# A change to a kernel

A Trainium2 kernel in raw Bass. Each change is traced through the code before it is run; then its result is given, and at the end why.

## The inputs

From the reference program:

~~~python
D_MODEL = 1024
BATCH = 1
SEQ = 256
DEPTH = 2
DEC_BATCH = 8
DEC_SEQ = 1
PAST_LEN = 1024
PAGE_SIZE = 128
N_ATTN_LAYERS = (DEPTH + 1) // 2
N_SSM_LAYERS = DEPTH // 2
RMS_EPS = 1e-6
MLA_HEADS = 16
QK_NOPE = 64
QK_ROPE = 32
V_DIM = 64
Q_RANK = 384
KV_RANK = 256
MLA_IN = Q_RANK + KV_RANK + QK_ROPE
ROPE_THETA = 10000.0
ATTN_SCALE = (QK_NOPE + QK_ROPE) ** -0.5
Q_BLOCK = 128
D_INNER = 2 * D_MODEL
SSM_HEAD_DIM = 64
SSM_HEADS = D_INNER // SSM_HEAD_DIM
SSM_GROUPS = 4
D_STATE = 128
CONV_W = 4
CONV_DIM = D_INNER + 2 * SSM_GROUPS * D_STATE
SSM_IN = D_INNER + CONV_DIM + SSM_HEADS
SSD_CHUNK = 128
DT_MIN = 0.001
DT_MAX = 0.1
D_FF = 2816
N_EXPERTS = 8
TOP_K = 2
D_FF_EXPERT = 2816
kernel_name = 'hybrid_mla_mamba2_moe_adaln_step'
F32 = jnp.float32
~~~

The reference program's inputs, by name, type and shape:

~~~text
x_prompt: float32 [1, 256, 1024]
x_sample: float32 [8, 1, 1024]
c_prompt: float32 [1, 1024]
c_sample: float32 [8, 1024]
cache_kv_latent: float32 [1, 80, 128, 256]
cache_k_rope: float32 [1, 80, 128, 32]
page_table: int32 [8, 8]
state_ssm: float32 [1, 8, 32, 64, 128]
state_conv: float32 [1, 8, 3, 3072]
w_ada: float32 [2, 1024, 6144]
b_ada: float32 [2, 6144]
norm_mix_g: float32 [2, 1024]
norm_ffn_g: float32 [2, 1024]
norm_final_g: float32 [1024]
mla_w_in: float32 [1, 1024, 672]
mla_q_norm_g: float32 [1, 384]
mla_kv_norm_g: float32 [1, 256]
mla_w_qb: float32 [1, 384, 1536]
mla_w_kvb: float32 [1, 256, 2048]
mla_w_o: float32 [1, 1024, 1024]
ssm_w_in: float32 [1, 1024, 5152]
ssm_conv_w: float32 [1, 4, 3072]
ssm_conv_b: float32 [1, 3072]
ssm_dt_bias: float32 [1, 32]
ssm_a_log: float32 [1, 32]
ssm_d: float32 [1, 32]
ssm_norm_g: float32 [1, 2048]
ssm_w_out: float32 [1, 2048, 1024]
ffn_w_gate: float32 [1, 1024, 2816]
ffn_w_up: float32 [1, 1024, 2816]
ffn_w_down: float32 [1, 2816, 1024]
moe_w_router: float32 [1, 1024, 8]
moe_w_gate: float32 [1, 8, 1024, 2816]
moe_w_up: float32 [1, 8, 1024, 2816]
moe_w_down: float32 [1, 8, 2816, 1024]
~~~

## The kernel

This version passes the check below. Parts that the changes do not touch are left out, as marked.

~~~python
from contextlib import ExitStack
import concourse.bass as bass
from concourse import mybir
F32 = mybir.dt.float32
I32 = mybir.dt.int32
ALU = mybir.AluOpType
ACT = mybir.ActivationFunctionType
AX = mybir.AxisListType.X
ds = bass.ds
P = 128
D = 1024
DC = D // P
TP = 256
NB = 8
T = TP + NB
TOKS = [(0, 128), (128, 128), (256, NB)]
EPS = 1e-6
H = 16
NOPE, ROPE, VD = 64, 32, 64
QK = NOPE + ROPE
QR, KVR = 384, 256
QC, KC = QR // P, KVR // P
# ... lines 23 to 28 left out
HG = SH // SG
# ... lines 30 to 33 left out
NE = 8
# ... lines 35 to 86 left out
    before = len(range((t % MS + WOUT) % NS, MOE, NS)) if t % MS < NS else 0
# ... lines 88 to 91 left out
C_COS, C_SIN = 768, 768 + T
C_ROT = C_SIN + T
C_SMASK = C_ROT + ROPE
# ... lines 95 to 100 left out
C_ALL = C_SPARE + 2
# ... lines 102 to 112 left out
def build(nc, a, o):
# ... lines 114 to 118 left out
    bank = [ctx.enter_context(nc.psum_tensor(f"bank{i}", [P, 512], F32)) for i in range(8)]
    xT = sb("xT", [P, DC, T])
    hT = sb("hT", [P, DC, T])
    cst = sb("cst", [P, C_ALL])
    vec = sb("vec", [P, V_ALL])
    mod = sb("mod", [P, 2, 48, 9])
    gsc = sb("gsc", [P, DC, 9])
    rstd = sb("rstd", [P, T])
    rvar = sb("rvar", [P, T])
    small = sb("small", [P, DC, NB])
    eps = sb("eps", [P, 2])
    ring = sb("ring", [P, NS, SLOT])
    ident = cst[:, C_ID:C_ID + P]
    ones = cst[:, C_ONE:C_ONE + P]
    ca = ExitStack()
    scT = sb("scT", [P, DC, 32], c=ca)
    adaS = sb("adaS", [P, 2, 512], c=ca)
    c0 = ExitStack()
    cn = sb("cn", [9, D], c=c0)
    vn = sb("vn", [P, 3, P], c=c0)
    xn = sb("xn", [P, 3, D], c=c0)
    c0.close()
    c1 = ExitStack()
    wkvb = sb("wkvb", [P, KC, 2 * D], c=c1)
    latcache = sb("latcache", [P, 4, NPG, KVR + ROPE], c=c1)
    wqb = latcache[:, 0:2, :, :].rearrange("p a b c -> p (a b c)")[:, 0:QC * H * QK].rearrange(
        "p (k n) -> p k n", k=QC)
    projT = sb("projT", [P, QC + KC, T], c=c1)
    krT = sb("krT", [P, 2, T], c=c1)
    qk_all = sb("qk_all", [P, H * (T + TP) + NB], c=c1)
    qT = qk_all[:, 0:H * T].rearrange("p (h t) -> p h t", h=H)
    kT = qk_all[:, H * T:H * (T + TP)].rearrange("p (h t) -> p h t", h=H)
    latT = qk_all[:, 0:2 * KC * PAST].rearrange("p (u c t) -> p u c t", u=2, c=KC)
    ropeT = qk_all[:, 2 * KC * PAST:2 * KC * PAST + 2 * PAST].rearrange("p (u t) -> p u t", u=2)
    ps_cols = PAST + NB
    sampP = qk_all[:, 6 * PAST:6 * PAST + ps_cols]
    olatS = sampP[:, 0:512]
    sampPT = qk_all[:, 6 * PAST + ps_cols:6 * PAST + ps_cols + (NPG + 1) * P].rearrange(
        "p (g t) -> p g t", g=NPG + 1)
    vtok = sb("vtok", [P, 2, H * VD], c=c1)
    wkT = sb("wkT", [64, 2, KVR], c=c1)
    qlatT = sb("qlatT", [P, KC, NB, 32], c=c1)
    qpeT = sb("qpeT", [P, NB, 32], c=c1)
    olatT = sb("olatT", [P, KC, NB, H], c=c1)
    ltok = sb("ltok", [P, 3, KVR + ROPE], c=c1)
# ... lines 164 to 170 stand in the diff
    rinv = sb("rinv", [P, 2, 2], c=c1)
    s8 = sb("s8", [P, NB], c=c1)
    m3 = sb("m3", [P, 3], c=c1)
    m1 = sb("m1", [P, 1], c=c1)
    nm1 = sb("nm1", [P, 1], c=c1)
    ssum3 = sb("ssum3", [P, 3], c=c1)
    ssum1 = sb("ssum1", [P, 2], c=c1)
    pages = sb("pages", [1, NB * NPG], I32, c=c1)
    c1.close()
    ca.close()
    oT = hT
    c2 = ExitStack()
    actT = sb("actT", [P, FC, T], c=c2)
    sgate = sb("sgate", [P, 2, T], c=c2)
    gaterow = sb("gaterow", [9, D], c=c2)
    gate_d = nc.dram_tensor("gate_d", [9, D], F32, kind="Internal").ap()
    c2.close()
    c3 = ExitStack()
    wr = sb("wr", [P, DC, NE], c=c3)
    xcT = sb("xcT", [P, IC, T], c=c3)
    bcT = sb("bcT", [P, 2 * SG, T], c=c3)
    sz = sb("sz", [P, IC, T], c=c3)
    convbuf = sb("convbuf", [P, 4 * (3 + T) + 2 * TP], c=c3)
    raw = convbuf[:, 0:4 * (3 + T)].rearrange("p (u t) -> p u t", u=4)
    acc = convbuf[:, 4 * (3 + T):].rearrange("p (u t) -> p u t", u=2)
    coff = convbuf[:, 0:8 * P].rearrange("p (u q t) -> p u q t", u=2, q=4)
    ecum = convbuf[:, 8 * P:12 * P].rearrange("p (q t) -> p q t", q=4)
    stT = sb("stT", [P, CVC, NB, 3], c=c3)
    usbuf = sb("usbuf", [P, CVC, 3 + 3 * NB], c=c3)
    usv = usbuf[:, :, :].rearrange("p c t -> p (c t)")
    tail = usv[:, 0:CVC * (3 + NB)].rearrange("p (c t) -> p c t", c=CVC)
    usy = usv[:, CVC * (3 + NB):CVC * (3 + 2 * NB)].rearrange("p (c t) -> p c t", c=CVC)
    ust = usv[:, CVC * (3 + 2 * NB):].rearrange("p (c t) -> p c t", c=CVC)
    btok = usv[:, 0:2 * P].rearrange("p (t n) -> p t n", t=2)
    cbT = usv[:, 2 * P:4 * P].rearrange("p (t n) -> p t n", t=2)
    dtbuf = sb("dtbuf", [P, 3, T], c=c3)
    dtw, dta, dtb = (dtbuf[:, i, :] for i in range(3))
    hin = dtbuf[:, :, :].rearrange("p i t -> p (i t)")[:, 0:512]
    prod = sb("prod", [P, 2 * T], c=c3)
    dtT, dtA = prod[:, 0:T], prod[:, T:2 * T]
    uout = prod[:, 0:4 * SN].rearrange("p (q n) -> p q n", q=4)
    xbc = prod[:, 0:P].rearrange("p (c b) -> p c b", c=IC)
    hp_ = sb("hp_", [P, 4], c=c3)
    feat = sb("feat", [P, 7, P], c=c3)
    wtok = sb("wtok", [P, 9, SH], c=c3)
# ... lines 216 to 268 left out
    keys = sb("keys", [P, NE], c=c4)
# ... lines 270 to 309 left out
    names = """vecs_in tokens_moved pool_in cond_silu rows_turned rows_copied ada_added ada_copied ada_turned x_ready
      sq_ready ss_ready std_ready h_scaled h_ready yin_read rows_scaled in0_copied ltok_turned ltok_copied v_done v_copied
      q_done q_copied k_done k_copied wk_turned wk_copied q_rotated q_ready qlat_done s_done s_maxed s_exp p_ready
      pt_turned pt_copied o_done o_copied lat_turned lat_copied rope_turned rope_copied samp_scored samp_maxed
# ... lines 314 to 351 left out
    def rope_of(b):
        return latcache[:, b, :, KVR:KVR + ROPE] if b < 4 else adaS[:, :, :].rearrange("p u (v g r) -> p (u v) g r", v=2, g=NPG)[:, b - 4]
# ... lines 354 to 359 left out
    def squares(k, c):
        return projT[:, c % (QC + KC), :] if k == 1 else hT[:, c, :]
    block = ctx.enter_context(nc.Block())
    @block.sync
    def _(sp):
# ... lines 365 to 376 left out
        sp.dma_start(cst[:], a["consts"]).then_inc(s["start_in"], 16)
# ... lines 378 to 453 left out
    def _(g):
# ... lines 455 to 462 left out
        g.dma_start(wkvb[:], a["mla_w_kvb"][0].rearrange("(c p) n -> p c n", p=P)).then_inc(s["pool_in"], 16)
        g.dma_start(wqb, a["mla_w_qb"][0].rearrange("(c p) n -> p c n", p=P)).then_inc(s["pool_in"], 16)
        g.memset(qpeT[0:ROPE, :, H:32], 0.0).then_inc(s["zeroed"], 1)
        g.memset(qlatT[:, :, :, H:32], 0.0).then_inc(s["zeroed"], 1)
        for b in (0, 1, 2, 3, 6, 7):
# ... lines 468 to 472 left out
            if b == 3:
                g.wait_ge(s["o_done"], H)
# ... lines 475 to 584 left out
    def _(pe):
        mm = pe.matmul
# ... lines 587 to 591 left out
        def keep_clock(b_, n):
            for _ in range(n):
                mm(b_[:, :], ident, cst[:, 0:512], start=True, stop=True)
# ... lines 595 to 609 left out
        def ada_partials(n, b_, free):
            pe.wait_ge(s["ada_copied"], free)
            for u in range(2):
                tile_ready(n + u)
                for k in range(4):
                    rows = slice(32 * k, 32 * k + 32)
                    m = mm(b_[rows, :], scT[:, 4 * u + k, :], slot4(n + u)[:, k, :], start=u == 0, stop=u == 1, skip_group_check=True)
                    if k % 2:
                        m.then_inc(s["units"], 1)
        def ada_turn(u, out, copied):
            pe.wait_ge(s["ada_copied"], copied)
            for q in range(4):
                m = mm(out[q], adaS[:, u, q * P:(q + 1) * P], cst[:, C_SEL:C_SEL + 9], start=True, stop=True)
            m.then_inc(s["ada_turned"], 1)
        pe.wait_ge(s["cond_silu"], 1)
        for q in range(5):
            if q < 4:
                ada_partials(ADA0 + 2 * q, bank[4 + q % 2], 2 if q < 2 else q + 1)
                for c in (2 * q, 2 * q + 1):
                    square_sum(0, c)
            if q:
                ada_turn((q - 1) % 2, [bank[6][:, 36 * (q - 1) + 9 * c:36 * (q - 1) + 9 * c + 9] for c in range(4)], q + 2)
        def adar_turn(j):
            out = bank[7][:, TP + 36 * j:TP + 36 * (j + 1)] if j < 7 else bank[3][:, 0:36]
            ada_turn(j % 2, [out[:, 9 * c:9 * c + 9] for c in range(4)], 4 + j + 3)
        for m_ in range(6):
            n = IN0 + m_ // 2
            if m_ % 2 == 0:
                tile_ready(n)
            if m_ >= 4:
                pe.wait_ge(s["in0_copied"], m_ - 3)
            width = P if m_ < 5 else ROPE
            out = bank[m_ % 4][:, 0:T] if m_ < 5 else bank[m_ % 4][64:96, 0:T]
            for k in range(DC):
                if m_ == 0:
                    pe.wait_ge(s["h_ready"], k + 1)
                m = mm(out, slot8(n)[:, k, (m_ % 2) * P:(m_ % 2) * P + width], hT[:, k, :], start=k == 0, stop=k == DC - 1)
            m.then_inc(s["units"], 1)
        pe.wait_ge(s["in0_copied"], 6)
        mm(bank[4][64:96, 0:T], cst[64:96, C_ROT:C_ROT + ROPE], krT[64:96, 0, :], start=True, stop=True).then_inc(s["lora_products"], 1)
        pe.wait_ge(s["lora_scalar"], 1)
        for b_, c_, n_ in ((6, QC, KC), (5, 0, QC)):
            for k in range(n_):
                m = mm(bank[b_][:, 0:T], ones, hT[:, c_ + k, :], start=k == 0, stop=k == n_ - 1)
            m.then_inc(s["lora_products"], 1)
        pe.wait_ge(s["lora_vector"], 1)
        pe.wait_ge(s["pool_in"], 48)
        wv = wkvb[:, :, :].rearrange("p c (h x) -> p c h x", h=H)
        for n in range(4):
            t, half = n // 2, n % 2
            for k in range(KC):
                m = mm(bank[n][:, :], projT[:, QC + k, t * P:(t + 1) * P], wv[:, k, 8 * half:8 * half + 8, NOPE:],
                       start=k == 0, stop=k == KC - 1)
            m.then_inc(s["v_done"], 1)
        pe.wait_ge(s["lora_vector"], 3)
        for t, (t0, tn) in enumerate(TOKS):
            b_ = bank[4 + t]
            for k in range(KC):
                pe.transpose(b_[0:tn, k * P:(k + 1) * P], projT[:, QC + k, t0:t0 + tn], ident)
# ... lines 669 to 679 stand in the diff
                m = mm(bank[7][:, q0:q0 + NB], wkT[:, h % 2, c * P:(c + 1) * P], qT[0:NOPE, h, TP:T], start=True, stop=True)
            m.then_inc(s["qlat_done"], 1)
        for h in range(H):
            if h < 2:
                pe.wait_ge(s["v_copied"], 4)
            if h == 0:
                pe.wait_ge(s["ltok_copied"], 3)
            if h == 0:
                pe.wait_ge(s["lora_vector"], 2)
            if h >= 2:
                pe.wait_ge(s["q_copied"], h - 1)
# ... lines 691 to 701 stand in the diff
                m = pe.transpose(bank[6][0:NOPE, c * P:(c + 1) * P], wkvb[:, c, h * P:h * P + NOPE], ident)
            m.then_inc(s["wk_turned"], 1)
            if h >= 1:
                head_back(h - 1)
            if h % 2 == 0:
                if h:
                    adar_turn(h // 2 - 1)
                ada_partials(ADAR + h, bank[3], 4 + h // 2 + 2)
        head_back(H - 1)
        adar_turn(7)
        def scores(h):
            b_ = bank[4 + h % 2]
            if h == 0:
                pe.wait_ge(s["q_ready"], H + 1)
                pe.wait_ge(s["k_copied"], H)
            if h >= 2:
                pe.wait_ge(s["s_exp"], h - 1)
            mm(b_[:, 0:TP], qT[0:QK, h, P:TP], kT[0:QK, h, :], start=True, stop=False, skip_group_check=True)
            mm(b_[:, P:TP], ident, cst[:, C_CAUSAL:C_CAUSAL + P], start=False, stop=True, skip_group_check=True)
            mm(b_[:, TP:TP + P], qT[0:QK, h, 0:P], kT[0:QK, h, 0:P], start=True, stop=False, skip_group_check=True)
            mm(b_[:, TP:TP + P], ident, cst[:, C_CAUSAL:C_CAUSAL + P], start=False, stop=True, skip_group_check=True).then_inc(s["s_done"], 1)
        def turn_p(h):
            pe.wait_ge(s["p_ready"], h + 1)
            if h >= 1:
                pe.wait_ge(s["pt_copied"], h)
            else:
                pe.wait_ge(s["wk_copied"], H)
            b_ = bank[6]
# ... lines 730 to 744 stand in the diff
            ada_turn(p % 2, [bank[2][:, 36 * p + 9 * q:36 * p + 9 * q + 9] for q in range(4)], 12 + p + 3)
        for h in range(H):
            if h + 1 < H:
                scores(h + 1)
            for p in ada1_pairs(h):
                if p:
# ... lines 751 to 760 stand in the diff
        for g_ in range(2):
            for j in range(4):
                b = 4 * g_ + j
                pe.wait_ge(lat_ready[b], 16 * 2 * NPG)
                for n in range(4):
                    c, half, i = n // 2, n % 2, 4 * b + n
                    if i == 0:
                        pe.wait_ge(s["s_exp"], H)
                    if i >= 2:
                        pe.wait_ge(s["lat_copied"], i - 1)
                    if j == 0 and n < 2 and g_ == 1:
                        pe.wait_ge(s["samp_pt_copied"], 3)
                    for q in range(4):
                        m = pe.transpose(bank[4 + i % 2][:, q * P:(q + 1) * P],
                                         lat_of(b)[:, 4 * half + q, c * P:(c + 1) * P], ident)
                    m.then_inc(s["lat_turned"], 1)
                for half in range(2):
                    i = 2 * b + half
                    if i == 0:
                        pe.wait_ge(s["pt_copied"], H)
                    if i >= 2:
                        pe.wait_ge(s["rope_copied"], i - 1)
                    for q in range(4):
                        m = pe.transpose(bank[6 + half][0:ROPE, q * P:(q + 1) * P],
                                         rope_of(b)[:, 4 * half + q, :], ident)
                    m.then_inc(s["rope_turned"], 1)
                if j % 2 == 0:
                    continue
                pe.wait_ge(s["lat_copied"], 4 * b + 4)
                pe.wait_ge(s["rope_copied"], 2 * b + 2)
                if j == 1 and g_ == 1:
                    pe.wait_ge(s["samp_exp"], 3)
                for half in (2, 0, 1):
                    for c in range(KC + 1):
                        for jj in (j - 1, j):
                            b2 = 4 * g_ + jj
                            rows = slice(32 * jj, 32 * jj + 32)
                            out = bank[half][rows, 0:512] if half < 2 else bank[2][rows, 0:NB]
                            if c < KC:
                                keys = latT[:, b2 % 2, c, 512 * half:512 * half + 512] if half < 2 else projT[:, QC + c, TP:T]
                                mm(out, qlatT[:, c, b2, :], keys, start=c == 0, stop=False, skip_group_check=True)
                            else:
                                keys = ropeT[0:ROPE, b2 % 2, 512 * half:512 * half + 512] if half < 2 else krT[0:ROPE, 1, TP:T]
                                m = mm(out, qpeT[0:ROPE, b2, :], keys, start=False, stop=True, skip_group_check=True)
                    m.then_inc(s["samp_scored"], 1)
# ... lines 806 to 813 left out
            for pg in range(NPG + 1):
                if pg % 4 == 0:
                    pe.wait_ge(s["samp_pt_copied"], 3 * g_ + pg // 4 + 1)
                for j in range(4):
                    rows, out = slice(32 * j, 32 * j + 32), bank[3][32 * j:32 * j + 32, KVR * g_:KVR * (g_ + 1)]
                    if pg < NPG:
                        mm(out, sampPT[:, pg, rows], lat_of(4 * g_ + j)[:, pg, :], start=pg == 0, stop=False, skip_group_check=True)
                    else:
                        m = mm(out, sampPT[0:NB, pg, rows], ltok[0:NB, 2, 0:KVR], start=False, stop=True, skip_group_check=True)
# ... lines 823 to 830 left out
        for h in range(H):
            out = bank[7][(h % 2) * 64:(h % 2) * 64 + 64, (h // 2) * NB:(h // 2 + 1) * NB]
            for c in range(KC):
                m = mm(out, wkvb[:, c, h * P + NOPE:(h + 1) * P], olatT[:, c, :, h], start=c == 0, stop=c == KC - 1)
# ... lines 835 to 953 left out
        for g_ in range(SG):
# ... lines 955 to 965 left out
            for half in range(2):
                if half:
                    z_chunks(*Z_AMID[g_][0])
                for t in range(2):
# ... lines 970 to 975 left out
                    for q in range(4):
                        hh = HG * g_ + 4 * half + q
                        m = mm(bank[(6, 2)[t]][:, q * P:(q + 1) * P], ident[0:SH, hh:hh + 1].to_broadcast([SH, P]), feat[0:SH, 5 + t, :], start=True, stop=True)
# ... lines 979 to 993 left out
            for half in range(2):
# ... lines 995 to 997 left out
                for pair in range(2):
                    c0_ = pair * TP
                    parts = []
                    for q in (2 * pair, 2 * pair + 1):
                        hh = 4 * half + q
                        parts.append((q, slice(hh * SP_, (hh + 1) * SP_), slice((q % 2) * 64, (q % 2) * 64 + 64)))
                    for q, x0, rows in parts:
                        mm(b_[rows, c0_:c0_ + P], xdt[:, 0, x0], gseg[:, half, 0, q, :], start=True, stop=True, skip_group_check=True)
                    for q, x0, rows in parts:
                        mm(b_[rows, c0_ + P:c0_ + TP], xdt[:, 1, x0], gseg[:, half, 1, q, :], start=True, stop=False, skip_group_check=True)
                    for q, x0, rows in parts:
                        m = mm(b_[rows, c0_ + P:c0_ + TP], hin[:, x0], coff[:, half, q, :], start=False, stop=True, skip_group_check=True)
# ... lines 1010 to 1058 left out
        ux = cst[:, C_UX:C_UX + P]
# ... lines 1060 to 1084 left out
        def gather_light(r):
            pe.wait_ge(s["rows_gathered"], r * ROWS_IN + 16)
            mm(bank[2][:, 0:NE], ident, cst[:, 0:NE], start=True, stop=True)
# ... lines 1088 to 1107 left out
        def return_rows(n):
            for k, t in enumerate(RETURNS):
# ... lines 1110 to 1114 left out
                if k == 0:
                    pe.wait_ge(s["ye_ready"], 3 * n + 6)
                    mm(bank[6][:, 0:NE], ident, cst[:, 0:NE], start=True, stop=True)
                for half in range(2):
                    rows = slice(64 * half, 64 * half + 64)
                    mm(bank[2 * k + half][0:tn, :], home[rows, 1, t0:t0 + tn], yeL[rows, :], start=False, stop=True).then_inc(s["rows_returned"], 1)
        with pe.Fori(0, rounds) as r:
            for p in range(NP):
# ... lines 1123 to 1146 left out
                def light_gate_up(g):
# ... lines 1148 to 1150 left out
                    for b_, kind in enumerate(("gate", "up")):
                        for i in range(DC // rows):
                            w = weights("light", kind, g, i).rearrange("p k (u v f) -> p k v u f", v=2, f=P)
                            for kk in range(rows):
                                k = rows * i + kk
                                for v_ in range(2):
                                    m = mm(bank[2][64 * v_:64 * v_ + 64, 256 * b_:256 * b_ + width // 2], hg[:, k, CAPH:CAPS], w[:, kk, v_],
                                           start=k == 0, stop=k == DC - 1, skip_group_check=True)
# ... lines 1159 to 1182 left out
                def light_down(g):
# ... lines 1184 to 1186 left out
                    for i in range(GROUPS[g][1] // 256):
                        w = weights("light", "down", g, i)
                        for q in range(2):
                            for v_ in range(2):
                                m = mm(bank[6][64 * v_:64 * v_ + 64, :], turnL[:, i, 64 * q:64 * q + 64], w[:, q, 512 * v_:512 * (v_ + 1)],
                                       start=g == 0 and i == 0 and q == 0, stop=g == NG - 1 and q == 1, skip_group_check=True)
# ... lines 1193 to 1224 left out
        for t in range(10):
            pe.wait_ge(moe_ready[t], rounds * (16 * MT // MS) + moe_value(t))
            mm(bank[7][:, 0:NE], ident, cst[:, 0:NE], start=True, stop=True)
    @block.scalar
    def _(act):
        f = act.activation
        def square(k, c):
            if k == 1 and c >= QC + KC:
                act.wait_ge(s["ss_ready"], k * DC + c - (QC + KC) + 1)
# ... lines 1234 to 1241 left out
        def x_row(n):
            t, half = n // 2, n % 2
            tn = TOKS[t][1]
            act.wait_ge(s["rows_turned"], DC + n + 1 + 6 * (n >= 2))
            f(yout[0:tn, t, 512 * half:512 * (half + 1)], bank[2 + n % 2][0:tn, :], ACT.Copy).then_inc(s["rows_copied"], 1)
        def norm_act(k, layer, shift):
            f(eps[:, 1:2], eps[:, 0:1], ACT.Sqrt)
            for c in range(DC):
                if k:
                    act.wait_ge(s["x_ready"], (k - 1) * DC + c + 1)
                else:
                    act.wait_ge(s["rows_copied"], c + 1)
                square(k, c)
            deviation(k)
            if k == 3:
                for n in range(2):
                    x_row(n)
            shift_in(k, layer, shift)
        act.dma_start(cn[0:1, :], a["c_prompt"]).then_inc(s["start_in"], 16)
        act.dma_start(cn[1:9, :], a["c_sample"]).then_inc(s["start_in"], 16)
        act.dma_start(vn[0:96, 0, :], a["b_ada"].rearrange("l (r p) -> (l r) p", p=P)).then_inc(s["vecs_in"], 16)
        act.dma_start(vn[96:112, 0, :], a["norm_mix_g"].rearrange("l (r p) -> (l r) p", p=P)).then_inc(s["vecs_in"], 16)
        act.dma_start(vn[112:128, 0, :], a["norm_ffn_g"].rearrange("l (r p) -> (l r) p", p=P)).then_inc(s["vecs_in"], 16)
        act.dma_start(vn[0:96, 1, :], a["ssm_conv_w"][0].rearrange("k (r p) -> (k r) p", p=P)).then_inc(s["vecs_in"], 16)
        act.dma_start(vn[96:120, 1, :], a["ssm_conv_b"][0].rearrange("(r p) -> r p", p=P)).then_inc(s["vecs_in"], 16)
        act.dma_start(vn[120:128, 1, :], a["norm_final_g"].rearrange("(r p) -> r p", p=P)).then_inc(s["vecs_in"], 16)
        act.dma_start(vn[0:3, 2, :], a["mla_q_norm_g"][0].rearrange("(r p) -> r p", p=P)).then_inc(s["vecs_in"], 16)
        act.dma_start(vn[3:5, 2, :], a["mla_kv_norm_g"][0].rearrange("(r p) -> r p", p=P)).then_inc(s["vecs_in"], 16)
        act.dma_start(vn[5:21, 2, :], a["ssm_norm_g"][0].rearrange("(r p) -> r p", p=P)).then_inc(s["vecs_in"], 16)
        act.wait_ge(s["start_turned"], 1)
        act.wait_ge(s["zeroed"], 1)
        f(scT[:, :, 0:9], bank[4][:, 0:9 * DC].rearrange("p (c n) -> p c n", c=DC), ACT.Silu).then_inc(s["cond_silu"], 1)
        norm_act(0, 0, 0)
        for m in range(6):
            act.wait_ge(s["units"], unit(IN0 + m // 2, m % 2))
            if m < 5:
                f(projT[:, m, :], bank[m % 4][:, 0:T], ACT.Copy).then_inc(s["in0_copied"], 1)
            else:
                f(krT[64:96, 0, :], bank[m % 4][64:96, 0:T], ACT.Copy).then_inc(s["in0_copied"], 1)
        act.wait_ge(s["in0_copied"], 6)
        f(hT[:, 0:5, :], projT[:], ACT.Square).then_inc(s["lora_scalar"], 1)
        for i, (b_, width) in enumerate(((6, KVR), (5, QR))):
            act.wait_ge(s["lora_products"], 2 + i)
            f(hT[:, b_, :], bank[b_][:, 0:T], ACT.Sqrt, scale=1.0 / width, bias=eps[:, 0:1]).then_inc(s["lora_scalar"], 1)
        for n in range(4):
            act.wait_ge(s["v_done"], n + 1)
            f(vtok[:, n // 2, 512 * (n % 2):512 * (n % 2 + 1)], bank[n][:], ACT.Copy).then_inc(s["v_copied"], 1)
# ... lines 1289 to 1296 stand in the diff
            f(wkT[:, h % 2, :], bank[6][0:NOPE, 0:KVR], ACT.Copy).then_inc(s["wk_copied"], 1)
        def exps(h):
            act.wait_ge(s["s_maxed"], h + 1)
            if h >= 2:
                act.wait_ge(s["pt_turned"], h - 1)
            b_, u = bank[4 + h % 2], h % 2
            f(pbuf[:, u, 0:TP], b_[:, 0:TP], ACT.Exp, bias=nmx[:, u, 0:1], scale=SCALE, accum_out=psumv[:, u, 0:1])
            f(pbuf[:, u, TP:TP + P], b_[:, TP:TP + P], ACT.Exp, bias=nmx[:, u, 1:2], scale=SCALE,
              accum_out=psumv[:, u, 1:2]).then_inc(s["s_exp"], 1)
        exps(0)
        for h in range(H):
# ... lines 1308 to 1316 stand in the diff
                if b == 0:
                    act.wait_ge(s["s_done"], H)
                    act.wait_ge(s["o_done"], H)
                if b >= 2:
                    act.wait_ge(s["samp_scored"], 3 * (b // 2))
                for n in range(4):
                    c, half, i = n // 2, n % 2, 4 * b + n
                    act.wait_ge(s["lat_turned"], i + 1)
                    f(latT[:, b % 2, c, 512 * half:512 * (half + 1)], bank[4 + i % 2][:], ACT.Copy).then_inc(s["lat_copied"], 1)
            act.wait_ge(s["samp_maxed"], g_ + 1)
            if g_:
                act.wait_ge(s["samp_pt_turned"], 3)
            f(sampP[:, 0:512], bank[0][:], ACT.Exp, bias=nm1[:], scale=SCALE, accum_out=ssum3[:, 0:1]).then_inc(s["samp_exp"], 1)
            f(sampP[:, 512:1024], bank[1][:], ACT.Exp, bias=nm1[:], scale=SCALE, accum_out=ssum3[:, 1:2]).then_inc(s["samp_exp"], 1)
            f(sampP[:, PAST:PAST + NB], s8[:], ACT.Exp, bias=nm1[:], scale=SCALE, accum_out=ssum3[:, 2:3]).then_inc(s["samp_exp"], 1)
        norm_act(1, 0, 3)
        def gate_silu(q, j):
            act.wait_ge(s["units"], j * 4 + unit(GU, q))
            f(sgate[:, q, :], bank[q][:, 0:T], ACT.Silu).then_inc(s["gate_silu"], 1)
        gate_silu(0, 0)
        gate_silu(1, 0)
        with act.Fori(1, FC // 2) as j:
            for q in range(2):
                act.wait_ge(s["act_ready"], j * 2 + (q - 1))
                gate_silu(q, j)
        norm_act(2, 1, 0)
        def conv_silu(c):
            act.wait_ge(s["conv_summed"], c + 1)
            out = xcT[:, c, 0:TP] if c < IC else bcT[:, c - IC, 0:TP]
            f(out, acc[:, c % 2, :], ACT.Silu, bias=vec[:, V_CB + c:V_CB + c + 1]).then_inc(s["conv_silu"], 1)
        for c in range(CVC):
            act.wait_ge(s["units"], unit(XBC + c // 2, c % 2))
            if c == 0:
                act.wait_ge(s["zeroed"], 4)
            if c >= 4:
                act.wait_ge(s["conv_summed"], c - 3)
            f(raw[:, c % 4, 3:3 + T], bank[c % 4][:, 0:T], ACT.Copy).then_inc(s["conv_copied"], 1)
            if c:
                conv_silu(c - 1)
        conv_silu(CVC - 1)
        def z_act(n0, n1):
            for n in range(n0, n1):
                act.wait_ge(s["units"], unit(ZW + n // 2, n % 2))
                f(sz[:, n, :], bank[n % 2][:, 0:T], ACT.Silu).then_inc(s["z_silu"], 1)
        act.wait_ge(s["dt_vector"], 1)
        act.wait_ge(s["pool_in"], 128)
# ... lines 1363 to 1376 left out
        f(xtok, bank[2][:, 0:P], ACT.Copy).then_inc(s["xs_copied"], 1)
        act.wait_ge(s["out_done"], 112)
        for g_ in range(SG):
            for n in range(4 * g_, 4 * g_ + 4):
# ... lines 1381 to 1384 left out
                for q in range(4):
                    hh = HG * g_ + 4 * half + q
                    ins = f(dseg[:, n % 2, q, :], bank[(6, 2)[t]][:, q * P:(q + 1) * P], ACT.Relu, bias=wtok[:, 5 + t, hh:hh + 1], scale=-1.0)
# ... lines 1388 to 1399 left out
            f(hin, bank[7][:], ACT.Copy).then_inc(s["hin_copied"], 1)
# ... lines 1401 to 1403 left out
            f(hout, bank[3][:].rearrange("p (q n) -> p q n", q=4), ACT.Copy).then_inc(s["hlast_copied"], 1)
# ... lines 1405 to 1409 left out
            for c in range(4 * g_, 4 * g_ + 4):
                ins = f(sz[:, c, 0:TP], xcT[:, c, 0:TP], ACT.Copy, scale=vec[:, V_SNG + c:V_SNG + c + 1])
# ... lines 1412 to 1423 left out
        for n in range(6):
# ... lines 1425 to 1427 left out
            f(htok[0:tn, t, 512 * half:512 * (half + 1)], bank[n % 4][0:tn, :], ACT.Copy).then_inc(s["rows_copied"], 1)
# ... lines 1429 to 1432 left out
        def gathered(r, p):
            cap = CAPS if p else CAPH
            for i in range(4):
                act.wait_ge(s["gathered"], r * GATHERS + (4 * p + 1 + i + 1 if p else i + 1))
                f(hg[:, 2 * i:2 * i + 2, 0:cap], bank[i % 2][:, 0:2 * CAPS].rearrange("p (j t) -> p j t", j=2)[:, :, 0:cap],
                  ACT.Copy).then_inc(s["hg_ready"], 1)
        with act.Fori(0, rounds) as r:
            for p in range(NP):
# ... lines 1441 to 1444 left out
                for hg_, lg in moe_steps(p):
# ... lines 1446 to 1449 left out
                    if p == 0 and lg == 0:
                        act.wait_ge(s["gathered"], r * GATHERS + 5)
                        f(hg[:, :, CAPH:CAPS], bank[2][:, :].rearrange("p (c t) -> p c t", c=DC), ACT.Copy).then_inc(s["hg_ready"], 1)
# ... lines 1453 to 1458 left out
                    if hg_ is not None:
                        act.wait_ge(s["moe_turned"], n * (2 * NG) + (events.index(("heavy", hg_)) + 1))
                        f(turnH[:, 0:width // P, :], bank[3][:, 0:width].rearrange("p (q t) -> p q t", t=P), ACT.Copy).then_inc(s["moe_copied"], 1)
# ... lines 1462 to 1478 left out
    def _(v):
# ... lines 1480 to 1508 left out
                if c == 0:
                    v.wait_ge(s["dve_step"], steps[0])
                    v.tensor_tensor(hT[:, :, TP:T], hT[:, :, TP:T], mod[:, layer, shift * DC:(shift + 1) * DC, 1:9],
                                    ALU.add).then_inc(s["h_scaled"], 1)
        def residual(c, src, layer, gate, free, ready="x_ready", count=None):
            g0 = gate * DC + c
            v.scalar_tensor_tensor(out=xT[:, c, 0:TP], in0=src[:, 0:TP], scalar=mod[:, layer, g0, 0:1], in1=xT[:, c, 0:TP],
                                   op0=ALU.mult, op1=ALU.add)
            v.tensor_tensor(small[:, c, :], src[:, TP:T], mod[:, layer, g0, 1:9], ALU.mult).then_inc(s[free], 1)
            v.wait_ge(s[free], c + 1 if count is None else count)
            v.tensor_tensor(xT[:, c, TP:T], xT[:, c, TP:T], small[:, c, :], ALU.add).then_inc(s[ready], 1)
        for c in range(DC):
            v.wait_ge(s["rows_turned"], c + 1)
            v.tensor_copy(xT[:, c, :], bank[c % 4][:, 0:T]).then_inc(s["rows_copied"], 1)
        v.wait_ge(s["start_turned"], 2)
        v.tensor_copy(vec[:], bank[5][:, 0:V_ALL]).then_inc(s["ada_copied"], 2)
        def ada_add(layer, ps, m0, m1, nth):
            v.tensor_tensor(mod[:, layer, m0:m1, :], ps.rearrange("p (m n) -> p m n", n=9),
                            bc(vec[:, V_BADA + 48 * layer + m0:V_BADA + 48 * layer + m1], [P, m1 - m0, 9]), ALU.add).then_inc(s["ada_added"], 1)
            v.wait_ge(s["ada_added"], nth)
        for q in range(4):
            v.wait_ge(s["units"], unit(ADA0 + 2 * q + 1))
            v.tensor_copy(adaS[:, q % 2, :], bank[4 + q % 2][:]).then_inc(s["ada_copied"], 1)
        v.wait_ge(s["std_ready"], 1)
        link(v.reciprocal(rstd[:], rvar[:]))
        v.wait_ge(s["ada_turned"], 4)
        ada_add(0, bank[6][:, 0:144], 0, 16, 1)
        norm(0, 0, 0, 1, V_GMIX)
        for i, (b_, c0_, c1_) in enumerate(((6, QC, QC + KC), (5, 0, QC))):
            v.wait_ge(s["lora_scalar"], 2 + i)
            link(v.reciprocal(hT[:, b_, :], hT[:, b_, :]))
            for c in range(c0_, c1_):
                ins = v.scalar_tensor_tensor(out=projT[:, c, :], in0=projT[:, c, :], scalar=vec[:, V_QG + c:V_QG + c + 1],
                                             in1=hT[:, b_, :], op0=ALU.mult, op1=ALU.mult)
            ins.then_inc(s["lora_vector"], 1)
        cos, sin = cst[64:96, C_COS:C_COS + T], cst[64:96, C_SIN:C_SIN + T]
        v.wait_ge(s["lora_products"], 1)
        v.tensor_tensor(ropet[64:96, :], bank[4][64:96, 0:T], sin, ALU.mult)
        link(v.tensor_tensor(krT[64:96, 1, :], krT[64:96, 0, :], cos, ALU.mult))
        link(v.tensor_tensor(krT[64:96, 1, :], krT[64:96, 1, :], ropet[64:96, :], ALU.add))
        v.tensor_copy(krT[0:ROPE, 1, TP:T], krT[64:96, 1, TP:T])
        v.tensor_copy(kT[64:96, :, :], mid(krT[64:96, 1, 0:TP], H)).then_inc(s["lora_vector"], 1)
        v.wait_ge(s["lora_vector"], 3)
        for t, (t0, tn) in enumerate(TOKS):
            v.wait_ge(s["ltok_turned"], t + 1)
            v.tensor_copy(ltok[0:tn, t, :], bank[4 + t][0:tn, 0:KVR + ROPE]).then_inc(s["ltok_copied"], 1)
# ... lines 1555 to 1561 stand in the diff
            if h % 2 == 0:
                v.wait_ge(s["units"], unit(ADAR + h + 1))
                v.tensor_copy(adaS[:, (h // 2) % 2, :], bank[3][:]).then_inc(s["ada_copied"], 1)
        v.wait_ge(s["qlat_done"], H)
        v.wait_ge(s["ada_turned"], 12)
        ada_add(0, bank[7][:, TP:TP + 252], 16, 44, 2)
        ada_add(0, bank[3][:, 0:36], 44, 48, 3)
        v.wait_ge(s["zeroed"], 3)
        v.tensor_copy(qlatT[:, :, :, 0:H], bank[7][:, 0:KC * H * NB].rearrange("p (c h b) -> p c b h", c=KC, h=H)).then_inc(s["q_ready"], 1)
        def maxima(h):
            b_, u = bank[4 + h % 2], h % 2
            v.wait_ge(s["s_done"], h + 1)
            v.tensor_reduce(mx[:, u, 0:1], b_[:, 0:TP], AX, ALU.max)
            link(v.tensor_reduce(mx[:, u, 1:2], b_[:, TP:TP + P], AX, ALU.max))
            v.tensor_scalar(nmx[:, u, :], mx[:, u, :], -SCALE, None, ALU.mult).then_inc(s["s_maxed"], 1)
        def normalise(h):
            u = h % 2
            v.wait_ge(s["s_exp"], h + 1)
            link(v.reciprocal(rinv[:, u, :], psumv[:, u, :]))
            v.tensor_scalar(pbuf[:, u, 0:TP], pbuf[:, u, 0:TP], rinv[:, u, 0:1], None, ALU.mult)
            v.tensor_scalar(pbuf[:, u, TP:TP + P], pbuf[:, u, TP:TP + P], rinv[:, u, 1:2], None, ALU.mult).then_inc(s["p_ready"], 1)
        maxima(0)
        for h in range(H):
            if h + 1 < H:
                maxima(h + 1)
            normalise(h)
            for p in ada1_pairs(h):
                v.wait_ge(s["units"], unit(ADA1 + 2 * p + 1))
                v.tensor_copy(adaS[:, p % 2, :], bank[3 + 4 * (p % 2)][:]).then_inc(s["ada_copied"], 1)
            if h >= 3 and h % 2:
                pair = h // 2 - 1
                v.wait_ge(s["o_done"], 2 * pair + 2)
                v.tensor_copy(oT[:, pair, 0:TP], bank[pair % 2][:, 0:TP]).then_inc(s["o_copied"], 1)
        v.wait_ge(s["o_done"], H)
        v.tensor_copy(oT[:, H // 2 - 1, 0:TP], bank[(H // 2 - 1) % 2][:, 0:TP]).then_inc(s["o_copied"], 1)
        v.wait_ge(s["ada_turned"], 24)
        ada_add(1, bank[2][:, 0:432], 0, 48, 4)
        for g_ in range(2):
            for j in range(4):
                b = 4 * g_ + j
                if b >= 2:
                    v.wait_ge(s["samp_scored"], 3 * (b // 2))
                for half in range(2):
                    v.wait_ge(s["rope_turned"], 2 * b + half + 1)
                    v.tensor_copy(ropeT[0:ROPE, b % 2, 512 * half:512 * (half + 1)], bank[6 + half][0:ROPE, :]).then_inc(s["rope_copied"], 1)
            v.wait_ge(s["samp_scored"], 6 * g_ + 4)
            link(v.tensor_tensor(s8[:], bank[2][:, 0:NB], cst[:, C_SMASK + NB * g_:C_SMASK + NB * (g_ + 1)], ALU.add))
# ... lines 1609 to 1626 left out
        for g_ in range(2):
            cols = slice(KVR * g_, KVR * (g_ + 1))
            ins = v.tensor_scalar(olatS[:, cols], bank[3][:, cols], ssum1[:, g_:g_ + 1], None, ALU.mult)
        ins.then_inc(s["osamp_copied"], 1)
        v.wait_ge(s["olat_group"], 3)
        v.tensor_copy(olatT[:], bank[4][:].rearrange("p (c b h) -> p c b h", c=KC, b=NB)[:, :, :, 0:H]).then_inc(s["osamp_copied"], 1)
# ... lines 1633 to 1687 left out
        for t in range(2):
            v.tensor_copy(feat[0:SH, t, :], L[:, t * P:(t + 1) * P])
            link(v.tensor_tensor_scan(feat[0:SH, 5 + t, :], cst[0:SH, C_ONE:C_ONE + P], X[:, t * P:(t + 1) * P], 0.0, ALU.mult, ALU.add))
# ... lines 1691 to 1750 left out
        def group(g_):
# ... lines 1752 to 1762 left out
            v.tensor_tensor(cbT, bank[7][:, 2 * P:4 * P].rearrange("p (t n) -> p t n", t=2), mid(cst[:, C_U:C_U + P], 2), ALU.mult).then_inc(s["cb_ready"], 1)
# ... lines 1764 to 1780 left out
            elif g_ < 3:
# ... lines 1782 to 1840 left out
        v.tensor_scalar(tags[:, :, :, 0], bc(cst[:, C_TOK:C_TOK + 3], [P, 3, NE]), 1.0, None, ALU.add)
# ... lines 1842 to 1844 left out
        v.tensor_copy(twice[:], mid(cst[:, C_IOTA:C_IOTA + CAPL], 2))
# ... lines 1846 to 1859 left out
        def top(src, out):
            link(v.tensor_reduce(r1[:], src, AX, ALU.max))
            link(v.tensor_tensor(rt[0][:], src, bc(r1[:], E3), ALU.is_equal))
            link(v.tensor_tensor(rt[0][:], rt[0][:], mid(cst[:, C_TIE:C_TIE + NE], 3), ALU.mult))
# ... lines 1864 to 1878 left out
        link(v.scalar_tensor_tensor(out=keys[:], in0=bank[7][:, 3 * NE:4 * NE], scalar=float(NE), in1=cst[:, C_KEY:C_KEY + NE],
                                    op0=ALU.mult, op1=ALU.add))
        E2 = [P, NE, NE]
        link(v.tensor_tensor(order8[:], keys[:].unsqueeze(1).to_broadcast(E2), bc(keys[:], E2), ALU.is_gt))
        link(v.tensor_reduce(rank[:], order8[:], AX, ALU.add))
        link(v.tensor_tensor(perm[:], rank[:].unsqueeze(1).to_broadcast(E2), bc(cst[:, C_IOTA:C_IOTA + NE], E2), ALU.is_equal))
# ... lines 1885 to 1893 left out
        iota, iota2 = cst[:, C_IOTA:C_IOTA + P], twice[:, :, :].rearrange("p v t -> p (v t)")
# ... lines 1895 to 1897 left out
        link(v.tensor_tensor(order8[:], perm[:], cst[:, C_IOTA:C_IOTA + NE].unsqueeze(1).to_broadcast(E2), ALU.mult))
# ... lines 1899 to 1914 left out
        def row_indices(r, n, p):
# ... lines 1916 to 1926 left out
            v.tensor_scalar(ixf[:, 0:1], bank[7][:, 0:1], 0.0, cst[:, C_SPARE:C_SPARE + 1], ALU.is_equal, ALU.mult)
            v.tensor_scalar(ixf[:, 1:2], bank[7][:, 8:9], 0.0, cst[:, C_SPARE + 1:C_SPARE + 2], ALU.is_equal, ALU.mult)
            v.tensor_scalar(ixf[:, 2:3], bank[7][:, 8:9], 2.0, cst[:, C_HALF:C_HALF + 1], ALU.mult, ALU.add).then_inc(s["index_ready"], 1)
# ... lines 1930 to 1937 left out
        def heavy_slot_rows(r, p):
            v.wait_ge(s["moe_used"], r * MT + moe_done(p, "heavy", "down", NG - 1))
            v.wait_ge(s["rows_added"], rows_in_memory(r, p))
            for half in range(2):
                cols = slice(512 * half, 512 * (half + 1))
                v.scalar_tensor_tensor(out=yeH[:, cols], in0=bank[4 + half][:], scalar=slotw[p % 2][:, 0, 1:2], in1=gainH[:, cols],
# ... lines 1944 to 1952 left out
        def keep_rows(r):
            for k, t in enumerate(RETURNS):
                tn = TOKS[t][1]
                dst = ysum2 if t == 2 else yout[:, t, :]
                for half in range(2):
                    cols = slice(512 * half, 512 * (half + 1))
                    v.wait_ge(s["rows_returned"], r * 6 + (2 * k + half + 1))
                    v.tensor_tensor(dst[:, cols], dst[:, cols], bank[2 * k + half][0:tn, :], ALU.add).then_inc(s["rows_kept"], 1)
# ... lines 1961 to 2033 left out
OUTS = [(1, TP, D), (NB, 1, D), (1, 1, TP, KVR), (1, 1, TP, ROPE), (1, NB, 1, KVR), (1, NB, 1, ROPE),
        (1, 1, SH, SP_, SN), (1, 1, 3, CVC * P), (1, NB, SH, SP_, SN), (1, NB, 3, CVC * P)]
def constants():
# ... lines 2037 to 2045 left out
    half = ROPE // 2
# ... lines 2047 to 2050 left out
    c[64:96, C_SIN:C_SIN + T] = np.concatenate([np.sin(ang), np.sin(ang)])
    for m in range(half):
        c[64 + m + half, C_ROT + m] = -1.0
        c[64 + m, C_ROT + m + half] = 1.0
# ... lines 2055 to 2077 left out
~~~

## The check

Each version is built for the chip and then run in the instruction-level simulator with its race detector on. The run must end, and the outputs must be finite and agree with the reference within bounds. A version can fail by a data race, a semaphore race, a deadlock, NaN or inf, wrong values, a read of memory that it has not written, or a refusal by the build. The simulator fills memory that was never written with NaN and refuses most reads of bytes that still belong to an earlier tile.

## Change 1, to the kernel above

~~~diff
--- before.py
+++ after.py
@@ -164,7 +164,7 @@
     ropet = rvar
     late = latcache[:, 3, :, :].rearrange("p g r -> p (g r)")
     pbuf = late[:, 0:768].rearrange("p (u t) -> p u t", u=2)
-    ptbuf = late[:, 768:1536].rearrange("p (u t) -> p u t", u=2)
+    ptbuf = late[:, 768:2304].rearrange("p (u t) -> p u t", u=4)
     mx = sb("mx", [P, 2, 2], c=c1)
     nmx = sb("nmx", [P, 2, 2], c=c1)
     psumv = sb("psumv", [P, 2, 2], c=c1)
@@ -669,11 +669,11 @@
             pe.transpose(b_[0:tn, KVR:KVR + ROPE], krT[64:96, 1, t0:t0 + tn], cst[64:96, C_ID + 64:C_ID + 96]).then_inc(s["ltok_turned"], 1)
         def head_back(h):
             pe.wait_ge(s["q_copied"], h + 1)
-            if h >= 2:
-                pe.wait_ge(s["q_ready"], h - 1)
-            elif h == 0:
+            if h:
+                pe.wait_ge(s["q_ready"], h)
+            else:
                 pe.wait_ge(s["ltok_copied"], 3)
-            mm(bank[4 + h % 2][64:96, 0:T], cst[64:96, C_ROT:C_ROT + ROPE], qT[64:96, h, :], start=True, stop=True).then_inc(s["q_rotated"], 1)
+            mm(bank[4][64:96, 0:T], cst[64:96, C_ROT:C_ROT + ROPE], qT[64:96, h, :], start=True, stop=True).then_inc(s["q_rotated"], 1)
             pe.wait_ge(s["wk_copied"], h + 1)
             for c in range(KC):
                 q0 = (c * H + h) * NB
@@ -691,11 +691,14 @@
             for k in range(QC):
                 m = mm(bank[h % 2][0:QK, 0:T], wqb[:, k, h * QK:(h + 1) * QK], projT[:, k, :], start=k == 0, stop=k == QC - 1)
             m.then_inc(s["q_done"], 1)
-            if h >= 2:
-                pe.wait_ge(s["k_copied"], h - 1)
-            for k in range(KC):
-                m = mm(bank[2][64 * (h % 2):64 * (h % 2) + NOPE, 0:TP], wkvb[:, k, h * P:h * P + NOPE], projT[:, QC + k, 0:TP], start=k == 0, stop=k == KC - 1)
-            m.then_inc(s["k_done"], 1)
+            if h % 2 == 0:
+                if h >= 4:
+                    pe.wait_ge(s["k_copied"], h - 2)
+                for k in range(KC):
+                    for hh in (h, h + 1):
+                        m = mm(bank[(2, 5)[h // 2 % 2]][64 * (hh % 2):64 * (hh % 2) + NOPE, 0:TP], wkvb[:, k, hh * P:hh * P + NOPE], projT[:, QC + k, 0:TP],
+                               start=k == 0, stop=k == KC - 1, skip_group_check=True)
+                m.then_inc(s["k_done"], 1)
             if h >= 1:
                 pe.wait_ge(s["wk_copied"], h)
             for c in range(KC):
@@ -730,15 +733,16 @@
             pe.transpose(b_[:, 0:P], pbuf[:, h % 2, TP:TP + P], ident)
             pe.transpose(b_[:, P:2 * P], pbuf[:, h % 2, 0:P], ident)
             pe.transpose(b_[:, 2 * P:3 * P], pbuf[:, h % 2, P:2 * P], ident).then_inc(s["pt_turned"], 1)
-        def values(h):
-            pair = h // 2
-            out = bank[pair % 2][(h % 2) * 64:(h % 2) * 64 + 64, :]
-            pe.wait_ge(s["pt_copied"], h + 1)
+        def values(pair):
+            pe.wait_ge(s["pt_copied"], 2 * pair + 2)
             if pair >= 2:
                 pe.wait_ge(s["o_copied"], pair - 1)
-            mm(out[:, 0:TP], vtok[:, 0, h * VD:(h + 1) * VD], ptbuf[:, h % 2, 0:TP], start=True, stop=False, skip_group_check=True)
-            mm(out[:, P:TP], vtok[:, 1, h * VD:(h + 1) * VD], ptbuf[:, h % 2, TP:TP + P], start=False, stop=True,
-               skip_group_check=True).then_inc(s["o_done"], 1)
+            for t, cols in ((0, slice(0, TP)), (1, slice(P, TP))):
+                for u in range(2):
+                    h = 2 * pair + u
+                    m = mm(bank[pair % 2][64 * u:64 * u + 64, cols], vtok[:, t, h * VD:(h + 1) * VD], ptbuf[:, h % 4, TP * t:TP * t + (TP, P)[t]],
+                           start=t == 0, stop=t == 1, skip_group_check=True)
+            m.then_inc(s["o_done"], 2)
         pe.wait_ge(s["ada_added"], 3)
         scores(0)
         def ada1_turn(p):
@@ -751,10 +755,10 @@
                     ada1_turn(p - 1)
                 ada_partials(ADA1 + 2 * p, bank[3 + 4 * (p % 2)], 12 + p + 1)
             turn_p(h)
-            if h >= 1:
-                values(h - 1)
+            if h % 2 == 0 and h:
+                values(h // 2 - 1)
         ada1_turn(11)
-        values(H - 1)
+        values(H // 2 - 1)
         pe.wait_ge(s["q_ready"], H + 1)
         pe.wait_ge(s["o_copied"], H // 2)
         pe.wait_ge(s["ada_added"], 4)
@@ -1289,8 +1293,8 @@
         for h in range(H):
             act.wait_ge(s["q_done"], h + 1)
             f(qT[0:QK, h, :], bank[h % 2][0:QK, 0:T], ACT.Copy).then_inc(s["q_copied"], 1)
-            act.wait_ge(s["k_done"], h + 1)
-            f(kT[0:NOPE, h, :], bank[2][64 * (h % 2):64 * (h % 2) + NOPE, 0:TP], ACT.Copy).then_inc(s["k_copied"], 1)
+            act.wait_ge(s["k_done"], h // 2 + 1)
+            f(kT[0:NOPE, h, :], bank[(2, 5)[h // 2 % 2]][64 * (h % 2):64 * (h % 2) + NOPE, 0:TP], ACT.Copy).then_inc(s["k_copied"], 1)
             act.wait_ge(s["wk_turned"], h + 1)
             if h >= 2:
                 act.wait_ge(s["qlat_done"], h - 1)
@@ -1308,9 +1312,9 @@
             if h + 1 < H:
                 exps(h + 1)
             act.wait_ge(s["pt_turned"], h + 1)
-            if h >= 2:
-                act.wait_ge(s["o_done"], h - 1)
-            f(ptbuf[:, h % 2, :], bank[6][:, 0:384], ACT.Copy).then_inc(s["pt_copied"], 1)
+            if h >= 4:
+                act.wait_ge(s["o_done"], 2 * (h // 2) - 2)
+            f(ptbuf[:, h % 4, :], bank[6][:, 0:384], ACT.Copy).then_inc(s["pt_copied"], 1)
         for g_ in range(2):
             for j in range(4):
                 b = 4 * g_ + j
@@ -1555,7 +1559,7 @@
         for h in range(H):
             v.wait_ge(s["q_rotated"], h + 1)
             v.wait_ge(s["q_copied"], h + 1)
-            v.tensor_tensor(ropet[64:96, :], bank[4 + h % 2][64:96, 0:T], sin, ALU.mult)
+            v.tensor_tensor(ropet[64:96, :], bank[4][64:96, 0:T], sin, ALU.mult)
             link(v.tensor_tensor(qT[64:96, h, :], qT[64:96, h, :], cos, ALU.mult))
             link(v.tensor_tensor(qT[64:96, h, :], qT[64:96, h, :], ropet[64:96, :], ALU.add))
             v.tensor_copy(qpeT[0:ROPE, :, h], qT[64:96, h, TP:T]).then_inc(s["q_ready"], 1)
~~~

### Trace

1. Hunks in order.
 - `ptbuf`: two slots to four, `late[:, 768:2304]`, in latcache slot 3.
 - `head_back`: always bank 4 rows 64:96; waits `q_ready >= h` for h >= 1.
 - k products: on even h, both heads of a pair, alternating banks 2 and 5; one `k_done` per pair; `k_copied >= h - 2` from h = 4.
 - `values(pair)`: two heads interleaved in bank `pair % 2`, one `o_done` increment of 2.
 - Call sites: `values(h // 2 - 1)` on even h, and `values(H // 2 - 1)` at the end.
 - Scalar k copy: `k_done >= h // 2 + 1`, bank 2 or 5.
 - Scalar pt copy: slot `h % 4`, `o_done >= 2 * (h // 2) - 2` from h = 4.
 - Vector rotation: reads bank 4.

2. `ptbuf` extent. `late` is `[P, NPG * (KVR + ROPE)]`. `qk_all` and `samp` code use 1024 past keys in pages of 128, so NPG = 8 and the width is 8 * 288 = 2304. 4 * 384 = 1536 and 768 + 1536 = 2304, an exact fit. `pbuf` ends at 768.

3. Does anything else live in columns 1536:2304 of slot 3? `wqb` takes slots 0 and 1: 2 * 2304 = 4608 = 3 * 16 * 96. The early tiles `cn`, `vn`, `xn` take 4096 + 1536 + 12288 = 17920 bytes from the base of c1, while slot 3 starts at 16384 + 3 * 9216 = 44032, beyond them. Page data arrive in slot 3 behind `if b == 3: g.wait_ge(s["o_done"], H)`. `o_done` reaches 16 only with the last `values(7)`, which is behind every read of `ptbuf`. Closed by that wait.

4. Bank 4 in `head_back`. Head h writes `bank[4][64:96]` after `q_ready >= h`. Vector increments `q_ready` once a head, after reading bank 4 for that head and after linked operations, so value h means head h - 1 has read it. For h = 0, `ltok_copied >= 3` covers the transposes in bank 4. Write after read holds for h = 1 (value 1), h = 7 (7) and h = 15 (15). Vector's read waits `q_rotated >= h + 1`, and only head h's product gives that.

5. Can the stronger wait close a cycle? PE calls `head_back(h)` in trip h + 1. Vector's trip h - 1 needs `q_rotated >= h` (from trip h) and `q_copied >= h`. Its trip h - 2, when even, also waits for the ADAR units of trip h - 2; PE issued these earlier, ahead of `head_back(h - 2)`. At trip 2, `adar_turn(0)` and `ada_partials(..., 7)` need `ada_copied` 7: 2 + 4 at the start, plus vector's head 0, which needs `head_back(0)` from trip 1. No cycle. At the end, `head_back(15)` needs head 14 from vector, whose `q_rotated` 15 came in trip 15.

6. Bank 5 as a k bank. The last earlier users: the sum of squares, read by the Sqrt, and `ltok` transposes for t = 1, copied by vector. PE waits `ltok_copied >= 3` at h = 0; the first k write into bank 5 is at h = 2. The sum of squares is finished before: the Sqrt precedes `lora_vector` 2, which h = 0 awaits. `head_back` no longer touches bank 5. Bank 2 at h = 0 held v chunk 2, closed by `v_copied >= 4`.

7. Reuse of k banks.
 - h = 0: bank 2, heads 0 and 1. h = 2: bank 5, heads 2 and 3.
 - h = 4: bank 2 again, `k_copied >= 2`, heads 0 and 1 copied.
 - h = 6: bank 5, `k_copied >= 4`. h = 14: index 7 % 2 = 1, bank 5, last used by heads 10 and 11, `k_copied >= 12`.
 Scalar waits `k_done` 1 for heads 0 and 1, 2 for heads 2 and 3, 8 for heads 14 and 15; each value is given after both products of its pair. Scalar's reads of one bank overlap only writes to the other, so no collision.

8. Does interleaving two groups in one bank spoil sums? Order is k = 0 head even, k = 0 head odd, k = 1 even, k = 1 odd. The even head writes partitions 0:64 and the odd one 64:128. The Trainium skill's PSUM page states that `first_mm` clears the bank only in the quadrants written, and that groups in different quadrants are independent. Both use K = 128, so no differing row tiles arise. The same page says matmuls start and complete in program order, so an increment on the last covers the pair.

9. Operands of the k product: `wkvb[:, k, hh * P:hh * P + NOPE]` is the nope part of head hh, ready by `pool_in >= 48`; `projT[:, QC + k]` by `lora_vector >= 1`. Producing head h + 1 one trip earlier adds no new input.

10. Scalar and PE in the first loop. Trip 0: q_done 1, k_done 1, wk_turned 1 all come from PE trip 0. Trip 1: PE issues no k; scalar passes with k_done 1; PE's `wk_copied >= 1` comes from scalar trip 0. Trip 4: PE's `k_copied >= 2` needs scalar trip 1, already forced by `q_copied >= 3`. The last trips repeat this. No block.

11. `values(pair)` arithmetic. t = 0: columns 0:256, `ptbuf[:, h % 4, 0:256]`, start. t = 1: columns 128:256, `ptbuf[:, h % 4, 256:384]`, accumulate and stop. The turn layout puts the second query block's two key halves accordingly: columns 0:128 are the transpose of `pbuf[TP:TP+P]` (queries 0, keys 0), 128:256 the keys 0 of queries 1, 256:384 the keys 1. The product terms equal the removed ones. Rows 0:64 and 64:128 keep quadrants apart as in step 8.

12. `ptbuf` ordering. Writer h = 4 reuses slot 0, waiting `o_done >= 2`, heads 0 and 1 done. h = 5 waits 2 for head 1; h = 6 and 7 wait 4 for heads 2 and 3; h = 15 waits 12, and its slot 3 was last read by head 11 in pair 5, exactly value 12. Reads wait `pt_copied >= 2 * pair + 2`.

13. Cycle among PE, scalar and vector? PE at h = 2 runs `values(0)` needing `pt_copied` 2, already met by `turn_p(2)`. Scalar copy 6 needs `o_done` 4, from `values(1)` at h = 4. Copy 14 needs 12, `values(5)` at h = 12. Vector at h = 3 waits `o_done` 2 from PE h = 2, after `p_ready` 3, given in vector h = 2. At h = 15 it waits 14, `values(6)` at PE h = 14. PE `values(2)` at h = 6 needs `o_copied` 1, from vector h = 3; `values(7)` needs 6, from vector h = 13. All earlier on each queue.

14. Other `o_done` waits printed are H, reached as 8 * 2. Waits in left-out lines cannot be judged, but a `>=` wait up to 16 is still met. PE alone increments `o_done`, so no rival increment exists.

15. Into the next phase: `scores(0)` on bank 4 waits `q_ready >= H + 1`, and `scores(1)` on bank 5 is behind `k_copied >= H`. Scalar's reads of bank 5 are therefore over. Closed by those waits.

16. Weighing. No fault was found in space, order, counts or values. The riskiest new access is the k product into bank 5 at h = 2, shared with the old `ltok` transposes and later scores; `ltok_copied >= 3` and `k_copied >= H` close it. The interleaved value groups rest on quadrant independence. The forecast is a pass.

Verdict before the run: it passes the check (chance of passing: 91 in 100).

### Result

The version passed the check. It also gave the right result on a Trainium2 chip.

## Why change 1 passed

A near version failed with a data race:

~~~text
PsumBankConflict: PSUM bank conflict (core 0): Activation READ(bank2) and the earlier PE WRITE(bank2) both use PSUM bank 2, partitions 64-95, and nothing orders them: the earlier instruction is PE instruction #192 and engine Activation is only synchronized with PE instructions through #182.
Prior Instruction I-3060 :  PE Matmult out=[dt.float32@bank2_set+33024:[[512, 64], [1, 256]]] in=[dt.float32@projT_set+792:[[1320, 128], [1, 256]], dt.float32@wkvb_set+384:[[4096, 128], [1, 64]]] start_tensor_calc=True stop_tensor_calc=False tile_size=(128, 64) tile_position=(0, 64) 
[cut]
~~~

From that version to this one:

~~~diff
--- before.py
+++ after.py
@@ -670,9 +670,9 @@
         def head_back(h):
             pe.wait_ge(s["q_copied"], h + 1)
-            if h >= 2:
-                pe.wait_ge(s["q_ready"], h - 1)
-            elif h == 0:
+            if h:
+                pe.wait_ge(s["q_ready"], h)
+            else:
                 pe.wait_ge(s["ltok_copied"], 3)
-            mm(bank[4 + h % 2][64:96, 0:T], cst[64:96, C_ROT:C_ROT + ROPE], qT[64:96, h, :], start=True, stop=True).then_inc(s["q_rotated"], 1)
+            mm(bank[4][64:96, 0:T], cst[64:96, C_ROT:C_ROT + ROPE], qT[64:96, h, :], start=True, stop=True).then_inc(s["q_rotated"], 1)
             pe.wait_ge(s["wk_copied"], h + 1)
             for c in range(KC):
@@ -695,8 +695,7 @@
                 if h >= 4:
                     pe.wait_ge(s["k_copied"], h - 2)
-                keys = bank[2][:, TP * (h // 2 % 2):TP * (h // 2 % 2) + TP]
                 for k in range(KC):
                     for hh in (h, h + 1):
-                        m = mm(keys[64 * (hh % 2):64 * (hh % 2) + NOPE, :], wkvb[:, k, hh * P:hh * P + NOPE], projT[:, QC + k, 0:TP],
+                        m = mm(bank[(2, 5)[h // 2 % 2]][64 * (hh % 2):64 * (hh % 2) + NOPE, 0:TP], wkvb[:, k, hh * P:hh * P + NOPE], projT[:, QC + k, 0:TP],
                                start=k == 0, stop=k == KC - 1, skip_group_check=True)
                 m.then_inc(s["k_done"], 1)
@@ -1296,5 +1295,5 @@
             f(qT[0:QK, h, :], bank[h % 2][0:QK, 0:T], ACT.Copy).then_inc(s["q_copied"], 1)
             act.wait_ge(s["k_done"], h // 2 + 1)
-            f(kT[0:NOPE, h, :], bank[2][64 * (h % 2):64 * (h % 2) + NOPE, TP * (h // 2 % 2):TP * (h // 2 % 2) + TP], ACT.Copy).then_inc(s["k_copied"], 1)
+            f(kT[0:NOPE, h, :], bank[(2, 5)[h // 2 % 2]][64 * (h % 2):64 * (h % 2) + NOPE, 0:TP], ACT.Copy).then_inc(s["k_copied"], 1)
             act.wait_ge(s["wk_turned"], h + 1)
             if h >= 2:
@@ -1561,5 +1560,5 @@
             v.wait_ge(s["q_rotated"], h + 1)
             v.wait_ge(s["q_copied"], h + 1)
-            v.tensor_tensor(ropet[64:96, :], bank[4 + h % 2][64:96, 0:T], sin, ALU.mult)
+            v.tensor_tensor(ropet[64:96, :], bank[4][64:96, 0:T], sin, ALU.mult)
             link(v.tensor_tensor(qT[64:96, h, :], qT[64:96, h, :], cos, ALU.mult))
             link(v.tensor_tensor(qT[64:96, h, :], qT[64:96, h, :], ropet[64:96, :], ALU.add))
~~~

The place most easily broken is the k products. With a pair written per even trip, PE may write heads 2 and 3 while Activation still copies head 1 (head 0's copy is already behind `wk_copied` 1): the only wait on `k_copied` in this loop starts at `if h >= 4`. The line that keeps this right is `bank[(2, 5)[h // 2 % 2]]`, in both the product and the copy. Heads 2 and 3 go to bank 5; at h = 4 bank 2 returns only after `k_copied` 2, and at h = 14 bank 5 returns after 12.

The near version kept both pairs in bank 2, in two halves of `TP` columns. The message names a PE write at offset 33024 = 64 * 512 + 256, so partition 64, column 256, with weights at `wkvb_set+384` = 3 * 128: head 3, first k step. The Activation read is likely head 1's copy, on rows 64:128 in columns 0:256. The columns are disjoint, yet the message counts bank and partitions. The PSUM page states the same rule: two engines in one bank and quadrant collide even at disjoint columns.

Bank 5 is free because `head_back` and its vector read moved to bank 4, where `q_ready >= h` orders the single buffer; `ltok_copied >= 3` retires the older bank 5 transposes. Interleaved heads occupy different quadrants, so one head's start does not clear the other's bits.

The trace in hindsight. The forecast was right. Step 7 decided it: bank 2 and bank 5 alternate, with `k_copied` 2, 4 and 12 at h = 4, 6 and 14. Steps 4 and 6 close the move of the rotation to bank 4 and the release of bank 5. Step 16 ranks the k product into bank 5 at h = 2, shared with the old transposes, as the riskiest access, while the near run shows the sharper risk was the overlap closed in step 7.

Step 3 relies on the layout made by `sb`, and step 14 on no other increment of `o_done`; both have left-out lines behind them. The pass settles the doubt over left-out `o_done` waits and over the interleaved groups for the simulator; the separate chip run gave the right result.

To carry over. When a change lets PE write the next product ahead of a copy by another engine, check that the two never share a PSUM bank and quadrant, since disjoint columns do not separate them; then check who used the replacement bank before and after.
